# A change to a kernel

A Trainium2 kernel in Tile. Each change is traced through the code before it is run; then its result is given, and at the end why.

## The inputs

From the reference program:

~~~python
D_MODEL = 1024
BATCH = 1
SEQ = 256
DEPTH = 2
GRID_W = 64
EPS = 1e-6
NA_HEADS = 8
NA_HEAD_DIM = 64
NA_WIN_R = 8
NA_WIN_C = 16
NA_QCOLS = 16
NA_KCOLS = 2 * NA_WIN_C
GLA_HEADS = 4
GLA_DK = 64
GLA_DV = 128
GLA_GATE_RANK = 16
GLA_GATE_TAU = 16.0
GLA_CHUNK = 64
MLA_HEADS = 4
MLA_Q_RANK = 256
MLA_KV_RANK = 256
MLA_NOPE = 128
MLA_ROPE = 64
MLA_V = 128
MLA_QBLOCK = 128
ROPE_THETA = 10000.0
D_FF = 2816
N_BRANCH = 3
NA_W = NA_HEADS * NA_HEAD_DIM
GLA_QK_W = GLA_HEADS * GLA_DK
GLA_V_W = GLA_HEADS * GLA_DV
MLA_QK_HEAD = MLA_NOPE + MLA_ROPE
MLA_V_W = MLA_HEADS * MLA_V
IN_SPLITS = (NA_W, NA_W, NA_W,
             GLA_QK_W, GLA_QK_W, GLA_V_W, GLA_V_W, GLA_GATE_RANK, GLA_GATE_RANK,
             MLA_Q_RANK, MLA_KV_RANK, MLA_ROPE,
             N_BRANCH * D_MODEL)
D_IN = 6752
kernel_name = "hybrid_na_gla_mla_macaron_encoder"
~~~

The reference program's inputs, by name, type and shape:

~~~text
x: float32 [1, 256, 1024]
ffn1_norm: float32 [2, 1024]
ffn1_w1: float32 [2, 1024, 2816]
ffn1_w3: float32 [2, 1024, 2816]
ffn1_w2: float32 [2, 2816, 1024]
mix_norm: float32 [2, 1024]
w_in: float32 [2, 1024, 6752]
na_q_norm: float32 [2, 64]
na_k_norm: float32 [2, 64]
na_rpb: float32 [2, 8, 15, 31]
gla_gf_up: float32 [2, 16, 256]
gla_gf_bias: float32 [2, 256]
gla_gb_up: float32 [2, 16, 256]
gla_gb_bias: float32 [2, 256]
gla_out_norm: float32 [2, 128]
mla_cq_norm: float32 [2, 256]
mla_ckv_norm: float32 [2, 256]
mla_w_uq: float32 [2, 256, 768]
mla_w_ukv: float32 [2, 256, 1024]
mla_q_norm: float32 [2, 192]
mla_k_norm: float32 [2, 192]
w_br_na: float32 [2, 512, 1024]
w_br_gla: float32 [2, 512, 1024]
w_br_mla: float32 [2, 512, 1024]
w_out: float32 [2, 1024, 1024]
ffn2_norm: float32 [2, 1024]
ffn2_w1: float32 [2, 1024, 2816]
ffn2_w3: float32 [2, 1024, 2816]
ffn2_w2: float32 [2, 2816, 1024]
~~~

## The kernel

This version passes the check below. Parts that the changes do not touch are left out, as marked.

~~~python
import numpy as np
import concourse.bass as bass
import concourse.tile as tile
from concourse import mybir
F32 = mybir.dt.float32
F32R = mybir.dt.float32r
BF = mybir.dt.bfloat16
I32 = mybir.dt.int32
AF = mybir.ActivationFunctionType
ALU = mybir.AluOpType
AX = mybir.AxisListType
DEPTH = 2
D = 1024
SEQ = 256
DFF = 2816
NCH = DFF // 256
NB = DFF // 128
EPS = 1e-6
GATE0 = 416
GATEN = 408
SPLIT_AHEAD = 2
RAW_BUFS = 3
HL_BUFS = 4
S2_BUFS = 31
FIRST_R = 2
ROW = {}
_o = 0
for _n, _w in (("gn", 128), ("qn", 192), ("kn", 192), ("cq", 256), ("ckv", 256)):
    ROW[_n] = (_o, _o + _w)
    _o += _w
ROWN = _o
COL = {"naq": 0, "nak": 1, "gf": 2, "gb": 4}
COLN = 6
class Task:
    def __init__(self, gen, wait):
        self.gen, self.wait, self.done = gen, wait, False
def body(tc, T):
    nc = tc.nc
    from contextlib import ExitStack
    ctx = ExitStack()
    with ctx:
        ctx.enter_context(tc.manual_schedule())
        cst = ctx.enter_context(tc.tile_pool(name="cst", bufs=1))
        wp = ctx.enter_context(tc.tile_pool(name="wp", bufs=1))
        sp = ctx.enter_context(tc.tile_pool(name="sp", bufs=1))
        sm = ctx.enter_context(tc.tile_pool(name="sm", bufs=1))
        pp = ctx.enter_context(tc.tile_pool(name="pp", bufs=1, space=bass.MemoryType.PSUM))
        PE, ACT, DVE, POOL = nc.tensor, nc.scalar, nc.vector, nc.gpsimd
        def s2(shape=(128, 512), dt=F32):
            return sp.tile(list(shape), dt, name="s2", tag="s2", bufs=S2_BUFS)
        def small(n, dt=F32, tag="sm", bufs=24):
            return sm.tile([128, n], dt, name=tag, tag=tag, bufs=bufs)
        def bank(tag, bufs):
            return pp.tile([128, 512], F32, name=tag, tag=tag, bufs=bufs)
        acc_t = lambda: bank("acc", 4)
        tr_t = lambda: bank("ta", 4)
        at_t = lambda: bank("ta", 4)
        units = []
        for l in range(DEPTH):
            W = T["layers"][l]
            for c in range(NB):
                units.append((W["f1_w13"][c], 2048))
            for u in range(NCH):
                units.append((W["f1_w2"][u], 2048))
            def add(nm):
                for kh in range(2):
                    units.append((W["in_" + nm][kh], 2048))
            add("m")
            add("gr")
            add("r")
            units.append((W["uq"], 1536))
            add("nv")
            add("nq")
            units.append((W["ukv"], 2048))
            add("gv")
            add("nk")
            for j in range(2):
                units.append((W["in_qk"][j], 2048))
            for g in range(4):
                for kh in range(2):
                    units.append((W["in_g"][g, kh], 4 * GATEN))
            for h in range(2):
                for kh in range(2):
                    units.append((W["in_late"][h, kh], 2048))
            for b in ("na", "mla", "gla"):
                for h in range(2):
                    units.append((W["br_" + b][h], 2048))
            for u in range(4):
                units.append((W["out"][u], 2048))
            for c in range(NB):
                units.append((W["f2_w13"][c], 2048))
            for u in range(NCH):
                units.append((W["f2_w2"][u], 2048))
        NU = len(units)
        raws, hls = {}, {}
        st = {"dma": 0, "hi": 0, "lo": 0, "next": 0}
        def dma_to(i):
            while st["dma"] <= min(i, NU - 1):
                j = st["dma"]
                ap, F = units[j]
                r = wp.tile([128, 2048], F32, name="raw", tag="raw", bufs=RAW_BUFS)
                if j == 0:
                    for q in range(4):
                        nc.sync.dma_start(out=r[:, q * 512:q * 512 + 512], in_=ap[:, q * 512:q * 512 + 512])
                else:
                    nc.sync.dma_start(out=r[:, :F], in_=ap)
                raws[j] = r
                st["dma"] += 1
        def half(p):
            j, h = divmod(p, 2)
            F = units[j][1]
            return j, h, slice(h * F // 2, (h + 1) * F // 2)
        def emit_hi():
            j, h, sl = half(st["hi"])
            dma_to(j)
            if h == 0:
                hls[j] = wp.tile([128, 2, 2048], F32R, name="hl", tag="hl", bufs=HL_BUFS)
            ACT.activation(out=hls[j][:, 0, sl], in_=raws[j][:, sl], func=AF.Copy)
            st["hi"] += 1
        def emit_lo():
            j, h, sl = half(st["lo"])
            hl, r = hls[j], raws[j]
            DVE.tensor_tensor(out=hl[:, 1, sl], in0=r[:, sl], in1=hl[:, 0, sl].bitcast(F32), op=ALU.subtract)
            st["lo"] += 1
            if h == 1:
                del raws[j]
                dma_to(j + RAW_BUFS)
        def split_to(n):
            n = min(n, 2 * NU)
            while st["lo"] < n:
                if st["hi"] == st["lo"]:
                    emit_hi()
                emit_lo()
        def unit():
            i = st["next"]
            st["next"] += 1
            split_to(2 * i + 3)
            return hls[i]
        def fill():
            lim = 2 * min(st["next"] + SPLIT_AHEAD, NU)
            while st["lo"] < st["hi"]:
                emit_lo()
            for _ in range(2 if st["hi"] < lim - 1 else 1):
                if st["hi"] < lim:
                    emit_hi()
        tasks = []
        def step(tk):
            try:
                tk.wait = next(tk.gen) or 1
            except StopIteration:
                tk.done = True
                tasks.remove(tk)
        def tick(fill_last=False):
            if not fill_last:
                fill()
            for tk in list(tasks):
                if tk.done:
                    continue
                tk.wait -= 1
                if tk.wait <= 0:
                    step(tk)
            if fill_last:
                fill()
        def spawn(gen, wait=1):
            tk = Task(gen, wait)
            tasks.append(tk)
            return tk
        def finish(tk):
            while not tk.done:
                step(tk)
        x = cst.tile([128, 2, D], F32, name="x")
        idt = cst.tile([128, 128], F32, name="idt")
        xT = cst.tile([128, 2, 2, 8, 128], F32R, name="xT")
        gates = cst.tile([128, 2, 2048], F32, name="gates")
        rope = cst.tile([128, 2, 2, 64], F32, name="rope")
        am = cst.tile([128, 64], I32, name="am")
        aT = [cst.tile([128, 2, 2, 128], F32, name=f"aT{t}") for t in range(2)]
        gcol = cst.tile([128, 8], F32, name="gcol")
        mhalf = cst.tile([128, 16], F32, name="mhalf")
        ones = cst.tile([128, 1], F32, name="ones")
        zT = cst.tile([32, 2, 256], F32R, name="zT")
        def load_consts():
            nc.sync.dma_start(out=rope, in_=T["rope"])
            nc.sync.dma_start(out=am, in_=T["am"])
            for t in range(2):
                POOL.memset(aT[t], 0.0)
        def load_gain(ap):
            g = small(8, tag="gain", bufs=2)
            nc.sync.dma_start(out=g, in_=ap)
            return g
        params = {}
        def load_params(l):
            W = T["layers"][l]
            row = sp.tile([128, ROWN], F32, name="row", tag="row", bufs=1)
            nc.sync.dma_start(out=row, in_=W["row"].partition_broadcast(128))
            col = sp.tile([128, COLN], F32, name="col", tag="col", bufs=2)
            nc.sync.dma_start(out=col, in_=W["col"])
            gup = sp.tile([32, 512], F32, name="gup", tag="gup", bufs=1)
            nc.sync.dma_start(out=gup, in_=W["gup"])
            params[l] = (row, col, gup)
        def junk(n):
            return sp.tile([128, 512], BF, name="junk", tag="junk", bufs=1)[:, :n]
        def split_bank(ps, hi, lo, n=512):
            ACT.activation(out=hi, in_=ps, func=AF.Copy)
            DVE.tensor_tensor(out=lo, in0=ps, in1=hi.bitcast(F32), op=ALU.subtract)
        rs_x = {}
        rs_sq, rs_b, ss_x = {}, {}, {}
        def xdst(t, h):
            return [xT[:, t, w, 4 * h:4 * h + 4, :].rearrange("p k n -> p (k n)") for w in range(2)]
        def norm_task(t, h, G):
            sl = slice(h * 512, h * 512 + 512)
            if h == 0:
                ss_x[t] = small(2)
            yield 1
            ps = tr_t()
            for k in range(4):
                PE.transpose(ps[:, k * 128:(k + 1) * 128], x[:, t, h * 512 + k * 128:h * 512 + k * 128 + 128], idt)
            for k in range(4):
                kk = 4 * h + k
                ACT.activation(out=xT[:, t, 0, kk, :], in_=ps[:, k * 128:(k + 1) * 128], func=AF.Copy,
                               scale=G[:, kk:kk + 1])
            for k in range(4):
                kk = 4 * h + k
                DVE.scalar_tensor_tensor(out=xT[:, t, 1, kk, :], in0=ps[:, k * 128:(k + 1) * 128],
                                         scalar=G[:, kk:kk + 1], in1=xT[:, t, 0, kk, :].bitcast(F32),
                                         op0=ALU.mult, op1=ALU.subtract)
            ACT.activation(out=junk(512), in_=x[:, t, sl], func=AF.Square, accum_out=ss_x[t][:, h:h + 1])
            if h == 1:
                rs_tk[t] = spawn(rs_task(t))
        rs_tk = {}
        def rs_task(t):
            ss = ss_x[t]
            DVE.tensor_tensor(out=ss[:, 0:1], in0=ss[:, 0:1], in1=ss[:, 1:2], op=ALU.add)
            r = rs_x[t] = small(1)
            DVE.tensor_scalar(ss[:, 1:2], ss[:, 0:1], 1.0 / D, EPS, op0=ALU.mult, op1=ALU.add)
            POOL.tensor_tensor(out=r, in0=ss[:, 1:2], in1=mhalf[:, 0:1], op=ALU.pow)
            yield 1
            for count in (64, 256):
                q = rs_sq[t, count] = small(1)
                DVE.tensor_scalar(q, r, r, 1.0 / count, op0=ALU.mult, op1=ALU.mult)
        def rs_ready():
            for t in range(2):
                finish(rs_tk[t])
        def rs_bcast():
            rs_ready()
            ps = tr_t()
            for t in range(2):
                PE.transpose(ps[:, t * 128:t * 128 + 128], rs_x[t].to_broadcast([128, 128]), idt)
            o = rs_b["x"] = sp.tile([128, 256], F32, name="rsb", tag="rsb", bufs=1)
            ACT.activation(out=o, in_=ps[:, :256], func=AF.Copy)
        def start_first():
            POOL.memset(mhalf, -0.5)
            POOL.memset(ones, 1.0)
            ACT.activation(out=junk(1), in_=ones, func=AF.Copy)
            nc.scalar.dma_start(out=gcol, in_=T["gcol"])
            nc.gpsimd.dma_start(out=idt, in_=T["ident"])
            xr = [s2((128, 2, 256)) for _ in range(4)]
            for j in range(2):
                raws[j] = wp.tile([128, 2048], F32, name="raw", tag="raw", bufs=RAW_BUFS)
            for q in range(4):
                sl = slice(q * 512, q * 512 + 512)
                nc.sync.dma_start(out=xr[q], in_=T["xT"][:, 2 * q:2 * q + 2, :])
                nc.sync.dma_start(out=raws[0][:, sl], in_=units[0][0][:, sl])
            for p in range(2):
                sl = slice(p * 1024, p * 1024 + 1024)
                nc.sync.dma_start(out=raws[1][:, sl], in_=units[1][0][:, sl])
            st["dma"] = 2
            hl = hls[0] = wp.tile([128, 2, 2048], F32R, name="hl", tag="hl", bufs=HL_BUFS)
# ... lines 269 to 272 left out
            def part(acc, hl, ks, b):
                o = acc[b][:, :256].rearrange("p (t n) -> p t n", t=2)
                for k in ks:
                    a = k * 256 + b * 128
                    mm(o, hl[:, 0, a:a + 128], xT[:, :, 0, k, :], k == 0, False)
                    mm(o, hl[:, 0, a:a + 128], xT[:, :, 1, k, :], False, False)
                    mm(o, hl[:, 1, a:a + 128], xT[:, :, 0, k, :], False, k == 7)
            accs = [[at_t(), at_t()], [acc_t(), acc_t()]]
            raw0 = raws[0]
            for q in range(4):
                sl = slice(q * 512, q * 512 + 512)
                ks = (2 * q, 2 * q + 1)
                for k in ks:
                    ACT.activation(out=xT[:, :, 0, k, :], in_=xr[q][:, k % 2, :].rearrange("p (t n) -> p t n", t=2),
                                   func=AF.Copy, scale=gcol[:, k:k + 1])
                ACT.activation(out=hl[:, 0, sl], in_=raw0[:, sl], func=AF.Copy)
                for k in ks:
                    DVE.scalar_tensor_tensor(out=xT[:, :, 1, k, :],
                                             in0=xr[q][:, k % 2, :].rearrange("p (t n) -> p t n", t=2),
                                             scalar=gcol[:, k:k + 1], in1=xT[:, :, 0, k, :].bitcast(F32),
                                             op0=ALU.mult, op1=ALU.subtract)
                DVE.tensor_tensor(out=hl[:, 1, sl], in0=raw0[:, sl], in1=hl[:, 0, sl].bitcast(F32), op=ALU.subtract)
                for b in range(2):
                    part(accs[0], hl, ks, b)
            st["next"] = 2
            for p in range(2):
                split_to(3 + p)
                for b in range(2):
                    part(accs[1], hls[1], range(4 * p, 4 * p + 4), b)
                if p == 0:
                    split_to(4)
            split_to(6)
            for t in range(2):
                ss_x[t] = small(2)
                for h in range(2):
                    ACT.activation(out=junk(512), in_=x[:, t, h * 512:h * 512 + 512], func=AF.Square,
                                   accum_out=ss_x[t][:, h:h + 1])
            for t in range(2):
                rs_tk[t] = run(rs_task(t))
                step(rs_tk[t])
            return accs
        def X(hl, k, t):
            return xT[:, t, hl, k, :]
        def mm(out, lhsT, rhs, start, stop):
            PE.matmul(out=out, lhsT=lhsT, rhs=rhs, start=start, stop=stop, skip_group_check=True)
        def burst(acc, lh, hl, ks, t, N, start, stop, k0=0):
            n = len(ks)
            for i, k in enumerate(ks):
                a, b = (i + k0) * N, (i + k0 + 1) * N
                mm(acc, lh(0, k, t), hl[:, 0, a:b], start and i == 0, False)
                mm(acc, lh(0, k, t), hl[:, 1, a:b], False, False)
                mm(acc, lh(1, k, t), hl[:, 0, a:b], False, stop and i == n - 1)
        def run(g):
            return spawn(g)
        def drain(f, t, acc):
            g = f(t, acc)
            if g is None:
                return None
            return run(g)
        def dense8(N, evac, pre=None, between=None):
            tks = []
            if pre is not None:
                ua, ub = unit(), unit()
                for t in range(2):
                    for h in range(2):
                        finish(pre[t, h])
                    acc = acc_t()
                    burst(acc[:, :N], X, ua, range(4), t, N, True, False)
                    tick(t == 0)
                    burst(acc[:, :N], X, ub, range(4, 8), t, N, False, True)
                    tks.append(drain(evac, t, acc))
                    tick()
                return tks
            accs = [acc_t(), acc_t()]
            for kh in range(2):
                u = unit()
                for t in range(2):
                    if kh == 0 and between:
                        between(t)
                    burst(accs[t][:, :N], X, u, range(4 * kh, 4 * kh + 4), t, N, kh == 0, kh == 1)
                    if kh:
                        tks.append(drain(evac, t, accs[t]))
                    tick()
            return tks
        def wide_out(first, lhs, nu, done):
            accs = {}
            hold = []
            for u in range(nu):
                hl = unit()
                if u >= nu - 2:
                    hold.append((u, hl))
                    continue
                for t in range(2):
                    if u == 0:
                        accs[t] = (acc_t(), acc_t())
                    wide_burst(accs[t], lhs, u, hl, t, u == 0, False)
                    tick()
            for t in range(2):
                for h in range(2):
                    for u, hl in hold:
                        for kk in range(2):
                            a = kk * 1024 + h * 512
                            mm(accs[t][h], lhs(0, u, kk, t), hl[:, 0, a:a + 512], False, False)
                            mm(accs[t][h], lhs(0, u, kk, t), hl[:, 1, a:a + 512], False, False)
                            mm(accs[t][h], lhs(1, u, kk, t), hl[:, 0, a:a + 512], False, u == nu - 1 and kk == 1)
                    done(t, h, accs[t][h])
                    tick(True)
        def wide_burst(acc, lhs, u, hl, t, start, stop):
            for kk in range(2):
                s, e = start and kk == 0, stop and kk == 1
                for w in range(2):
                    for h in range(2):
                        mm(acc[h], lhs(0, u, kk, t), hl[:, w, kk * 1024 + h * 512:kk * 1024 + h * 512 + 512],
                           s and w == 0, False)
                for h in range(2):
                    mm(acc[h], lhs(1, u, kk, t), hl[:, 0, kk * 1024 + h * 512:kk * 1024 + h * 512 + 512], False, e)
        def ffn(norms, after, prefetch, first=None, out=None):
            uT = {}
            def tform(i, hl, t):
                acc = acc_t()
                burst(acc[:, :256], X, hl, range(8), t, 256, True, True)
                s = s2((128, 128))
                if not rs_tk[t].done and t not in rs_x:
                    step(rs_tk[t])
                ACT.activation(out=s, in_=acc[:, :128], func=AF.Silu, scale=rs_x[t])
                DVE.scalar_tensor_tensor(out=s, in0=acc[:, 128:256], scalar=rs_x[t], in1=s,
                                         op0=ALU.mult, op1=ALU.mult)
                return s
            def tr_task(us):
                ps = tr_t().rearrange("p (k t n) -> p k t n", k=2, t=2)
                for t in range(2):
                    for i in range(2):
                        PE.transpose(ps[:, i, t, :], us[i, t], idt)
                for i in range(2):
                    o = uT[i] = s2((128, 2, 256), F32R)
                    split_bank(ps[:, i].rearrange("p t n -> p (t n)"), o[:, 0, :], o[:, 1, :])
                return
                yield
            def fdrain(i, a, b=None):
                g = s2((128, 2, 256))
                rb = rs_b["x"]
                if b is None:
                    for j in range(2):
                        ACT.activation(out=g[:, j, :], in_=a[j][:, 256:], func=AF.Copy)
                        DVE.tensor_tensor(out=g[:, j, :], in0=a[j][:, :256], in1=g[:, j, :], op=ALU.add)
                    POOL.tensor_tensor(out=g, in0=g, in1=rb[:, None, :].to_broadcast([128, 2, 256]), op=ALU.mult)
                    yield 1
                else:
                    DVE.tensor_tensor(out=g[:, 0, :], in0=a, in1=rb, op=ALU.mult)
                    DVE.tensor_tensor(out=g[:, 1, :], in0=b, in1=rb, op=ALU.mult)
                ACT.activation(out=g[:, 0, :], in_=g[:, 0, :], func=AF.Silu)
                yield 1
                DVE.tensor_tensor(out=g[:, 0, :], in0=g[:, 0, :], in1=g[:, 1, :], op=ALU.mult)
                o = uT[i] = s2((128, 2, 256), F32R)
                ACT.activation(out=o[:, 0, :], in_=g[:, 0, :], func=AF.Copy)
                yield 1
                DVE.tensor_tensor(out=o[:, 1, :], in0=g[:, 0, :], in1=o[:, 0, :].bitcast(F32), op=ALU.subtract)
            def fform(i):
                hl = unit()
                acc = [(at_t() if first is not None and i == 3 else acc_t()) for _ in range(2)]
                for b in range(2):
                    o = acc[b].rearrange("p (w t n) -> p w t n", w=2, t=2)
                    for k in range(8):
                        a = k * 256 + b * 128
                        both = xT[:, :, :, k, :].rearrange("p t w n -> p w t n")
                        mm(o, hl[:, 0, a:a + 128], both, k == 0, False)
                        mm(o[:, 0], hl[:, 1, a:a + 128], xT[:, :, 0, k, :], False, k == 7)
                    if b == 0:
                        tick()
                if i == (FIRST_R if first is not None else 2):
                    rs_bcast()
                    if first is not None:
                        for j in range(2):
                            drains[j] = run(fdrain(j, first[j][0][:, :256], first[j][1][:, :256]))
                        for j, a in held:
                            drains[j] = run(fdrain(j, a))
                if "x" in rs_b:
                    drains[i] = run(fdrain(i, acc))
                else:
                    held.append((i, acc))
                tick()
            us, drains, held = {}, {}, []
            if first is None:
                h2 = [unit(), unit()]
                for t in range(2):
                    finish(norms[t, 0])
                    finish(norms[t, 1])
                    for i in range(2):
                        us[i, t] = tform(i, h2[i], t)
                        tick(t == 0)
                utr = spawn(tr_task(us), 2)
            for i in range(2, NB):
                fform(i)
                if i == 4:
                    prefetch()
                    if first is not None:
                        load_consts()
                    if first is None:
                        finish(utr)
            def lhs(hl, u, kk, t):
                if 2 * u + kk in drains:
                    finish(drains.pop(2 * u + kk))
                return uT[2 * u + kk][:, hl, t * 128:t * 128 + 128]
            def done(t, h, acc):
                w = 512 if out is None else 256
                for a in range(0, 512, w):
                    sl = slice(h * 512 + a, h * 512 + a + w)
                    DVE.scalar_tensor_tensor(out=x[:, t, sl], in0=acc[:, a:a + w], scalar=0.5, in1=x[:, t, sl],
                                             op0=ALU.mult, op1=ALU.add)
                    if out is not None:
                        nc.sync.dma_start(out=out[t * 128:(t + 1) * 128, sl], in_=x[:, t, sl])
                if out is None:
                    after(t, h)
            wide_out(True, lhs, NCH, done)
        def mixer(l, norms, after, prefetch):
            W = T["layers"][l]
            row, col, gup = params.pop(l)
            R = {k: row[:, a:b] for k, (a, b) in ROW.items()}
            gqk_na = small(1)
            DVE.scalar_tensor_tensor(out=gqk_na, in0=col[:, 0:1], scalar=0.125, in1=col[:, 1:2],
                                     op0=ALU.mult, op1=ALU.mult)
            sg, cn, rl, nqk, nav, gvt, ssr = {}, {}, {}, {}, {}, {}, {}
            def pow_(ss, n):
                r = small(n)
                POOL.tensor_tensor(out=r[:, :n], in0=ss[:, :n], in1=mhalf[:, :n], op=ALU.pow)
                return r
            def mean(ss, n, count, t=None):
                DVE.tensor_scalar(ss[:, :n], ss[:, :n], 1.0 / count if t is None else rs_sq[t, count], EPS,
                                  op0=ALU.mult, op1=ALU.add)
            def ev_gr(t, acc):
                s = sg[t] = s2()
                ACT.activation(out=s, in_=acc, func=AF.Silu, scale=rs_x[t])
                POOL.tensor_tensor(out=s.rearrange("p (h v) -> p h v", h=4),
                                   in0=s.rearrange("p (h v) -> p h v", h=4),
                                   in1=R["gn"][:, None, :].to_broadcast([128, 4, 128]), op=ALU.mult)
            def ev_m(t, acc):
                ss = small(2)
                for j in range(2):
                    ACT.activation(out=junk(256), in_=acc[:, j * 256:j * 256 + 256], func=AF.Square,
                                   accum_out=ss[:, j:j + 1])
                mean(ss, 2, 256, t)
# ... lines 514 to 516 left out
                c = cn[t] = s2()
                for j, nm in enumerate(("cq", "ckv")):
                    sl = slice(j * 256, j * 256 + 256)
                    DVE.scalar_tensor_tensor(out=c[:, sl], in0=acc[:, sl], scalar=r[:, j:j + 1], in1=R[nm],
                                             op0=ALU.mult, op1=ALU.mult)
            cT = {}
            def c_task(deps):
                for d in deps:
                    finish(d)
                yield 1
                for j in range(2):
                    ps = tr_t().rearrange("p (k t n) -> p k t n", k=2, t=2)
                    for t in range(2):
                        for k in range(2):
                            PE.transpose(ps[:, k, t, :], cn[t][:, j * 256 + k * 128:j * 256 + k * 128 + 128], idt)
                    hi, lo = s2(dt=F32R), s2(dt=F32R)
                    split_bank(ps.rearrange("p k t n -> p (k t n)"), hi, lo)
                    cT[j] = (hi, lo)
                    yield 1
            def ev_r(t, acc):
                r = rl[t] = small(96, tag="rl", bufs=2)
                DVE.tensor_scalar(r, acc[:, :96], rs_x[t], None, op0=ALU.mult)
                ACT.activation(out=gates[:, t, :GATE0], in_=acc[:, 96:512], func=AF.Copy, scale=rs_x[t])
                ssr[t] = small(1)
                ACT.activation(out=junk(64), in_=r[:, :64], func=AF.Square, accum_out=ssr[t])
            def ev_g(g):
                def f(t, acc):
                    a = GATE0 + g * GATEN
                    ACT.activation(out=gates[:, t, a:a + GATEN], in_=acc[:, :GATEN], func=AF.Copy, scale=rs_x[t])
                return f
# ... lines 547 to 561 left out
            def ev_copy(dst):
                def f(t, acc):
                    dst[t] = s2()
                    ACT.activation(out=dst[t], in_=acc, func=AF.Copy, scale=rs_x[t])
                return f
            def ev_v(t, acc):
                v = s2()
                ACT.activation(out=v, in_=acc, func=AF.Copy, scale=rs_x[t])
                yield 3
                for j in range(4):
                    if t == 0:
                        nav[j] = s2()
                    k0 = min(max(16 * j - 8, 0), 32)
                    for r in range(2):
                        nc.sync.dma_start(out=nav[j][64 * t + 32 * r:64 * t + 32 * r + 32, :],
                                            in_=v[64 * r + k0:64 * r + k0 + 32, :])
            yT = {}
            def normalise(P, sums):
                rs = small(2)
                DVE.reciprocal(rs, sums)
                for t in range(2):
                    (POOL if t else DVE).tensor_scalar(P[:, t, :], P[:, t, :], rs[:, t:t + 1], None, op0=ALU.mult)
            def p_trans(P):
                ps = tr_t().rearrange("p (b t n) -> p b t n", b=2, t=2)
                for t in range(2):
                    for b in range(2):
                        PE.transpose(ps[:, b, t, :], P[:, t, b * 128:b * 128 + 128], idt)
                hi, lo = s2((128, 2, 256), F32R), s2((128, 2, 256), F32R)
                split_bank(ps.rearrange("p b t n -> p b (t n)"), hi, lo)
                return hi, lo
            def ysplit(ps, key, j):
                hi, lo = s2(dt=F32R), s2(dt=F32R)
                split_bank(ps, hi, lo)
                yT[key, j] = (hi, lo)
            def four(src, base):
                ps = tr_t().rearrange("p (k t n) -> p k t n", k=2, t=2)
                for t in range(2):
                    for k in range(2):
                        a = base + k * 128
                        PE.transpose(ps[:, k, t, :], src[t][:, a:a + 128], idt)
                return ps.rearrange("p k t n -> p k (t n)")
            naT = {}
            def na_tr(nm, deps):
                for d in deps:
                    finish(d)
                yield 1
                for j in range(2):
                    ps = four([nqk[nm, 0], nqk[nm, 1]], j * 256)
                    o = naT[nm, j] = s2((128, 2, 256))
                    if nm == "q":
                        ACT.activation(out=o.rearrange("p k (c r) -> p k r c", r=4),
                                       in_=ps.rearrange("p k (r c) -> p k r c", r=4), func=AF.Copy, scale=gqk_na)
                    else:
                        DVE.tensor_copy(o, ps)
                    yield 1
            def na_chain(deps):
                for d in deps:
                    finish(d)
                bias = {}
                def bias_load(p):
                    if p < 4:
                        bias[p] = s2((128, 2, 2, 128))
                        nc.sync.dma_start(out=bias[p], in_=W["bias"][p])
# ... lines 625 to 627 left out
                for i in range(4 + 2):
                    if i < 4:
                        bias_load(i + 1)
                        q, k = naT["q", i // 2], naT["k", i // 2]
                        ps = [at_t()[:, :256].rearrange("p (g n) -> p g n", g=2) for _ in range(2)]
                        for g in range(2):
                            for s in range(2):
                                r = slice(s * 64, s * 64 + 64)
                                for jj in range(2):
                                    j = 2 * g + jj
                                    k0 = min(max(16 * j - 8, 0), 32)
                                    kj = k[r, i % 2, :].rearrange("p (r c) -> p r c", r=4)[:, :, k0:k0 + 32]
                                    o = ps[s][jj * 64:jj * 64 + 64, g, :].rearrange("p (r c) -> p r c", r=4)
                                    mm(o, q[r, i % 2, j * 64:j * 64 + 64], kj, True, True)
                        m, sm_ = small(4), small(4)
                        P = s2((128, 2, 2, 128))
# ... lines 644 to 651 left out
                        for s in range(2):
                            for g in range(2):
                                e = slice(2 * s + g, 2 * s + g + 1)
                                ACT.activation(out=P[:, s, g, :], in_=P[:, s, g, :], func=AF.Exp,
                                               bias=m[:, e], accum_out=sm_[:, e])
                    yield 1
                    if i >= 2:
                        p = i - 2
                        ps = at_t()
                        PT = PTs.pop(p)
                        for j in range(4):
                            for s in range(2):
                                h = 2 * p + s
                                o = ps[s * 64:s * 64 + 64, :256].rearrange("p (r c) -> p c r", r=4)
                                mm(o[:, 16 * j:16 * j + 16, :], nav[j][:, h * 64:h * 64 + 64],
                                   PT[:, s, j // 2, (j % 2) * 64:(j % 2) * 64 + 64], True, True)
                        if p % 2 == 0:
                            yT["na", p // 2] = (s2(dt=F32R), s2(dt=F32R))
                        hi, lo = yT["na", p // 2]
                        sl = slice((p % 2) * 256, (p % 2) * 256 + 256)
                        split_bank(ps[:, :256], hi[:, sl], lo[:, sl])
                    if i < 4:
                        rs = small(4)
                        DVE.reciprocal(rs, sums[i])
                        P4 = Ps[i].rearrange("p s g n -> p (s g) n")
                        POOL.tensor_tensor(out=P4, in0=P4, in1=rs[:, :, None].to_broadcast([128, 4, 128]), op=ALU.mult)
                    if 1 <= i < 5:
                        P = Ps.pop(i - 1)
                        ps = tr_t().rearrange("p (s g n) -> p s g n", s=2, g=2)
                        for s in range(2):
                            for g in range(2):
                                PE.transpose(ps[:, s, g, :], P[:, s, g, :], idt)
                        PT = PTs[i - 1] = s2((128, 2, 2, 128))
                        if i % 2:
                            ACT.activation(out=PT, in_=ps, func=AF.Copy)
                        else:
                            DVE.tensor_copy(PT, ps)
                    yield 1
            mq, mk, mv, mr = {}, {}, {}, {}
            def ev_uq(t, accs):
                ss = small(4)
                for h in range(4):
                    a = accs[h // 2]
                    ACT.activation(out=junk(192), in_=a[:, (h % 2) * 192:(h % 2) * 192 + 192], func=AF.Square,
                                   accum_out=ss[:, h:h + 1])
# ... lines 697 to 701 left out
                for h in range(4):
                    a, o = accs[h // 2], (h % 2) * 192
                    DVE.scalar_tensor_tensor(out=mq[t][:, h * 128:h * 128 + 128], in0=a[:, o:o + 128],
                                             scalar=r[:, h:h + 1], in1=R["qn"][:, :128], op0=ALU.mult, op1=ALU.mult)
                    DVE.scalar_tensor_tensor(out=mr[t][:, h, :], in0=a[:, o + 128:o + 192],
                                             scalar=r[:, h:h + 1], in1=R["qn"][:, 128:], op0=ALU.mult, op1=ALU.mult)
            def ev_ukv(t, accs):
                ss = small(4)
                for h in range(4):
                    a = accs[h // 2]
                    ACT.activation(out=junk(128), in_=a[:, (h % 2) * 256:(h % 2) * 256 + 128], func=AF.Square,
                                   accum_out=ss[:, h:h + 1])
# ... lines 714 to 717 left out
                for j in range(2):
                    v = accs[j].rearrange("p (h n) -> p h n", h=2)[:, :, 128:]
                    vh, vl = (a.rearrange("p (h n) -> p h n", h=4)[:, 2 * j:2 * j + 2, :] for a in mv[t])
                    ACT.activation(out=vh, in_=v, func=AF.Copy)
# ... lines 722 to 724 left out
                for h in range(4):
                    a, o = accs[h // 2], (h % 2) * 256
                    DVE.scalar_tensor_tensor(out=mk[t][:, h * 128:h * 128 + 128], in0=a[:, o:o + 128],
                                             scalar=r[:, h:h + 1], in1=R["kn"][:, :128], op0=ALU.mult, op1=ALU.mult)
                    DVE.scalar_tensor_tensor(out=mr[t][:, 4 + h, :], in0=rl[t][:, :64],
                                             scalar=r[:, h:h + 1], in1=R["kn"][:, 128:], op0=ALU.mult, op1=ALU.mult)
            def up_proj(j, N, ev, tks):
                hl = unit()
                def go(t):
                    accs = [at_t(), at_t()]
                    for c in range(2):
                        acc = accs[c]
                        for k in range(2):
                            a, b = k * 2 * N + c * N, k * 2 * N + c * N + N
# ... lines 739 to 742 left out
                            mm(acc[:, :N], xl, hl[:, 0, a:b], False, k == 1)
                    tks.append(drain(ev, t, accs))
                    tick()
                return go
            mT = {}
            def mla_chain(deps):
                for d in deps:
                    finish(d)
                tms = []
                for t in range(2):
                    r8 = mr[t]
                    tm = s2((128, 8, 64))
                    tms.append(tm)
                    sn = rope[:, t, 1, :]
                    POOL.tensor_tensor(out=tm[:, :, :32], in0=r8[:, :, 32:],
                                       in1=sn[:, None, :32].to_broadcast([128, 8, 32]), op=ALU.mult)
                    POOL.tensor_tensor(out=tm[:, :, 32:], in0=r8[:, :, :32],
                                       in1=sn[:, None, 32:].to_broadcast([128, 8, 32]), op=ALU.mult)
                yield 1
# ... lines 762 to 773 left out
                for nm in ("q", "k"):
                    ps = four(mrf, 0 if nm == "q" else 256)
                    hi, lo = mT[nm, "r"] = s2((128, 2, 256), F32R), s2((128, 2, 256), F32R)
                    split_bank(ps, hi, lo)
# ... lines 778 to 780 left out
                for i in range(2 + 2):
                    if i < 2:
                        ps = [at_t().rearrange("p (t n) -> p t n", t=2) for _ in range(2)]
                        for t in range(2):
                            tt = slice(t * 128, t * 128 + 128)
# ... lines 786 to 802 left out
                        for s in range(2):
                            h = 2 * i + s
                            P = Ps[h] = s2((128, 2, 256))
# ... lines 806 to 810 left out
                    if i >= 2:
                        p = i - 2
                        ps = at_t().rearrange("p (k n) -> p k n", k=2)
                        for s in range(2):
                            h = 2 * p + s
                            PT = PTs.pop(h)
# ... lines 817 to 888 left out
            def gla_chain(deps):
# ... lines 890 to 922 left out
                S = {}
# ... lines 924 to 1018 left out
            def sig_task():
                for q in range(4):
                    for t in range(2):
                        sl = slice(q * 512, q * 512 + 512)
                        ACT.activation(out=gates[:, t, sl], in_=gates[:, t, sl], func=AF.Sigmoid)
                        yield 1
            sig_tk = spawn(sig_task())
            late = {}
            def ev_late(h):
                def f(t, acc):
                    late[h, t] = s2()
                    ACT.activation(out=late[h, t], in_=acc, func=AF.Sigmoid, scale=rs_x[t])
                return f
# ... lines 1032 to 1056 left out
            def mix_task(h, t):
                m = mixed.pop((h, t))
                ps = tr_t()
                for k in range(4):
                    PE.transpose(ps[:, k * 128:k * 128 + 128], m[:, k * 128:k * 128 + 128], idt)
                split_bank(ps, *xdst(t, h))
                return
                yield
# ... lines 1065 to 1069 left out
            branch(2, "gla")
            def lhs(hl, u, kk, t):
                finish(mt[u // 2, t])
                return X(hl, 2 * u + kk, t)
            def done(t, h, acc):
                sl = slice(h * 512, h * 512 + 512)
                DVE.tensor_tensor(out=x[:, t, sl], in0=acc, in1=x[:, t, sl], op=ALU.add)
                after(t, h)
            wide_out(True, lhs, 4, done)
        def spawner(ap, into, params_of=None):
            G = []
            def f(t, h):
                into[t, h] = spawn(norm_task(t, h, G[0]), 1)
            def prefetch():
                G.append(load_gain(ap))
                if params_of is not None:
                    load_params(params_of)
            return f, prefetch
        first = start_first()
        n = None
        for l in range(DEPTH):
            W = T["layers"][l]
# ... lines 1092 to 1099 left out
def _tok(a):
    return np.ascontiguousarray(a)
def _k4(w):
    n = w.shape[1]
    return _tok(w.reshape(2, 4, 128, n).transpose(0, 2, 1, 3).reshape(2, 128, 4 * n))
def _kt(w, kk):
    k, n = w.shape
    return _tok(w.reshape(k // (128 * kk), kk, 128, n).transpose(0, 2, 1, 3).reshape(k // (128 * kk), 128, kk * n))
def _rel_index():
    j, q, p = np.arange(4)[:, None, None], np.arange(64)[:, None], np.arange(128)
    r, c = q % 4, 16 * j + q // 4
    k0 = np.clip(16 * j - 8, 0, 32)
    kr, kc = p // 32, k0 + p % 32
    c0 = np.clip(c - 8, 0, 48)
    ok = (kc >= c0) & (kc < c0 + 16)
    dr = np.broadcast_to(kr - r + 7, ok.shape)
    dc = np.clip(kc - c + 15, 0, 30)
    return dr, dc, ok
def _rope():
    half = 32
    import jax
    import jax.numpy as jnp
    with jax.default_device(jax.devices("cpu")[0]):
        inv = 10000.0 ** (-jnp.arange(half, dtype=jnp.float32) / half)
        ang = jnp.arange(SEQ, dtype=jnp.float32)[:, None] * inv[None, :]
        cos, sin = np.asarray(jnp.cos(ang)), np.asarray(jnp.sin(ang))
    a = np.stack([np.concatenate([cos, cos], 1), np.concatenate([-sin, sin], 1)], 1)
    return _tok(a.reshape(2, 128, 2, 64).transpose(1, 0, 2, 3)).astype(np.float32)
def layout(inp):
    A = {}
# ... lines 1130 to 1137 left out
    for l in range(DEPTH):
# ... lines 1139 to 1172 left out
        col[:, 0] = np.tile(inp["na_q_norm"][l], 2)
        col[:, 1] = np.tile(inp["na_k_norm"][l], 2)
# ... lines 1175 to 1184 left out
_OUTS = [((1, SEQ, D), "float32")]
def kernel(**inputs):
# ... lines 1187 to 1190 left out
    T = {"layers": [{} for _ in range(DEPTH)]}
    for name, a in arrays.items():
        ap = nc.dram_tensor("in_" + name, a.shape, mybir.dt.from_np(a.dtype), kind="ExternalInput").ap()
# ... lines 1194 to 1197 left out
    T["out"] = nc.dram_tensor("out_x", (SEQ, D), F32, kind="ExternalOutput").ap()
# ... lines 1199 to 1203 left out
~~~

## The check

Each version is built for the chip and then run in the instruction-level simulator with its race detector on. The run must end, and the outputs must be finite and agree with the reference within bounds. A version can fail by a data race, a semaphore race, a deadlock, NaN or inf, wrong values, a read of memory that it has not written, or a refusal by the build. The simulator fills memory that was never written with NaN and refuses most reads of bytes that still belong to an earlier tile. Tile gives a tile its slot at its first write; tiles of one tag take their slots in the order in which the code first writes them, while other ready work may be reordered; a deadlock over slots is found when the kernel is built. The race detector takes semaphore waits and drains, with what follows from them, as order. Queue order serves between TensorE's matmuls and transposes, except in the row-tile case below; on another engine it does not order a compute instruction's write after an earlier compute instruction's read, whatever the distance. It also counts as data races, when nothing orders them, two engines on one PSUM bank and 32-partition quadrant, reads included; two matmuls from different row tiles of one tiling mode into one bank and quadrant; and two Pool instructions in which different Q7 cores both read or both write the same 16 partitions, the cores being counted from each operand's start partition. A wait on an engine's compute instruction covers its earlier compute instructions. Most reads of SBUF or PSUM bytes last written under another tensor's name are refused, padding included.

## Change 1, to the kernel above

~~~diff
--- before.py
+++ after.py
@@ -315,6 +315,19 @@
             return xT[:, t, hl, k, :]
         def mm(out, lhsT, rhs, start, stop):
             PE.matmul(out=out, lhsT=lhsT, rhs=rhs, start=start, stop=stop, skip_group_check=True)
+        rows = (slice(0, 64), slice(64, 128))
+        def duo(P, Q, between=None):
+            def half(op, r, first, last):
+                out, lhsT, rhs, start, stop = op
+                mm(out, lhsT[rows[r]], rhs[rows[r]], start and first, stop and last)
+            for p, q in zip(P, Q):
+                half(p, 0, True, False)
+                half(q, 1, True, False)
+            if between is not None:
+                between()
+            for p, q in zip(P, Q):
+                half(p, 1, False, True)
+                half(q, 0, False, True)
         def burst(acc, lh, hl, ks, t, N, start, stop, k0=0):
             n = len(ks)
             for i, k in enumerate(ks):
@@ -362,11 +375,11 @@
                 if u >= nu - 2:
                     hold.append((u, hl))
                     continue
-                for t in range(2):
-                    if u == 0:
+                if u == 0:
+                    for t in range(2):
                         accs[t] = (acc_t(), acc_t())
-                    wide_burst(accs[t], lhs, u, hl, t, u == 0, False)
-                    tick()
+                duo(*(wide_burst(accs[t], lhs, u, hl, t, u == 0, False) for t in range(2)), between=tick)
+                tick()
             for t in range(2):
                 for h in range(2):
                     for u, hl in hold:
@@ -378,14 +391,17 @@
                     done(t, h, accs[t][h])
                     tick(True)
         def wide_burst(acc, lhs, u, hl, t, start, stop):
+            ops = []
             for kk in range(2):
                 s, e = start and kk == 0, stop and kk == 1
                 for w in range(2):
                     for h in range(2):
-                        mm(acc[h], lhs(0, u, kk, t), hl[:, w, kk * 1024 + h * 512:kk * 1024 + h * 512 + 512],
-                           s and w == 0, False)
+                        ops.append((acc[h], lhs(0, u, kk, t), hl[:, w, kk * 1024 + h * 512:kk * 1024 + h * 512 + 512],
+                                    s and w == 0, False))
                 for h in range(2):
-                    mm(acc[h], lhs(1, u, kk, t), hl[:, 0, kk * 1024 + h * 512:kk * 1024 + h * 512 + 512], False, e)
+                    ops.append((acc[h], lhs(1, u, kk, t), hl[:, 0, kk * 1024 + h * 512:kk * 1024 + h * 512 + 512],
+                                False, e))
+            return ops
         def ffn(norms, after, prefetch, first=None, out=None):
             uT = {}
             def tform(i, hl, t):
@@ -430,15 +446,15 @@
             def fform(i):
                 hl = unit()
                 acc = [(at_t() if first is not None and i == 3 else acc_t()) for _ in range(2)]
+                ops = [[], []]
                 for b in range(2):
                     o = acc[b].rearrange("p (w t n) -> p w t n", w=2, t=2)
                     for k in range(8):
                         a = k * 256 + b * 128
                         both = xT[:, :, :, k, :].rearrange("p t w n -> p w t n")
-                        mm(o, hl[:, 0, a:a + 128], both, k == 0, False)
-                        mm(o[:, 0], hl[:, 1, a:a + 128], xT[:, :, 0, k, :], False, k == 7)
-                    if b == 0:
-                        tick()
+                        ops[b].append((o, hl[:, 0, a:a + 128], both, k == 0, False))
+                        ops[b].append((o[:, 0], hl[:, 1, a:a + 128], xT[:, :, 0, k, :], False, k == 7))
+                duo(*ops, between=tick)
                 if i == (FIRST_R if first is not None else 2):
                     rs_bcast()
                     if first is not None:
~~~

### Trace

1. The diff, hunk by hunk.
   - Hunk 1 adds `rows` and `duo`. Each matmul becomes two, on partitions 0:64 and 64:128 of `lhsT` and `rhs`, into the same `out`. It touches the start/stop flags and the PE row tile.
   - Hunk 2, `wide_out`: four `acc` tiles are created at `u == 0`. The bursts of t=0 and t=1 go through `duo`, with one `tick` between the passes and one after.
   - Hunk 3, `wide_burst`: it returns 12 ops and issues nothing. The `lhs(...)` calls now run before any matmul of the unit.
   - Hunk 4, `fform`: the 16 ops for `acc[0]` and the 16 for `acc[1]` go through `duo`. The `tick` moves from between the banks to between the passes.

2. Are the new operands legal? In `fform`, `lhsT` is `hl[0:64, 0, a:a+128]` or the same at 64:128, float32r. `rhs` is `both[0:64]` or `both[64:128]`, 512 moving elements. Both start at the same partition, 0 or 64. The output starts at PSUM partition 0, spans 128 partitions and is at most 512 fp32 wide. The Trainium skill, "TensorE: Matmul & The Clock Gate", says the tile position must match the operands' start partitions, at 0/32/64/96; these do. The inner `half` is local to `duo`, so `emit_hi` and `emit_lo` still see the outer one. Whether float32r has a further limit under row tiling, the Trainium skill does not say.

3. Are the sums right if the matmuls take effect in issue order? Take `fform`, `acc[0]` as P. Pass 1, op 0: `half(p, 0, True, False)` has `start and first` true and writes all 512 columns with rows 0:64 of k=0. Ops 1 to 15 have start False and add. Pass 2 has `first` False throughout, so nothing clears the bank again, and rows 64:128 are added for all 16 ops. Q does the same with the halves swapped; its op 0 carries start through `half(q, 1, True, False)`. In `wide_burst` at u=0, ops 0 and 1 (kk=0, w=0, h=0 and 1) carry start, one per bank. At u=1 and u=8 all flags are False. The unchanged hold loop (u=9, 10) sets stop. Every contraction row is counted once, with one start per bank, so the arithmetic is intact.

4. Do the `acc` slots (4 bufs) still cycle? `start_first` holds two `acc` and two `ta` tiles. `fform(2)` takes the other two `acc` slots, now both first written before its middle `tick`. `run(fdrain(i, acc))` followed by the closing `tick()` steps the drain, and its first segment holds every read of `a[j]`. So `fform(4)` finds the slots that `first[1]` held, and `fform(21)` finds those of i=19, with their reads already emitted. `wide_out` at u=0 first writes `accs[0][0]`, `accs[1][0]`, `accs[0][1]`, `accs[1][1]` and needs all four slots. These belong to i=20 and i=21, both read by the end of `fform(21)`. No cycle forms in `ffn`. For the mixer's `wide_out` the last `acc` readers sit in `branch`, which is left out.

5. Does the moved `tick` disturb `hl` (4 bufs)? In `fform(2)` of the first FFN, `unit()` sets `next` to 3 and calls `split_to(7)`. The middle `fill` has `lim` = 10 and emits hi halves 7 and 8. Half 8 opens unit 4 in the slot of unit 0, whose matmuls were issued in `start_first`. Unit 2, still to be read by pass 2, keeps its own slot. On any trip `fill` reaches at most unit i+2, so it cannot claim the slot in use. Tick counts stay at two per `fform` and two per unit of `wide_out`.

6. Does the earlier `lhs` evaluation read too soon? `lhs` calls `finish(drains.pop(...))` or `finish(mt[u // 2, t])` before returning the view, so the writes of `uT` and `xT` are emitted ahead of all matmuls of that unit. At u=8 it needs `uT[16]` and `uT[17]`, drained several ticks before. Writer precedes reader in every case.

7. Which row tiles write which bank? Trace `fform(2)`, with A = `acc[0]` and B = `acc[1]`, all four quadrants of each.
   - Pass 1: op 0 rows 0:64 into A, op 0 rows 64:128 into B, and so on to op 15 rows 0:64 into A, op 15 rows 64:128 into B. Within the pass each bank has one row tile.
   - `between()` is `tick`.
   - Pass 2: `half(p, 1, False, True)` writes A from rows 64:128, and `half(q, 0, False, True)` writes B from rows 0:64.
   On the PE queue, op 15 of pass 1 into B from rows 64:128 has a single matmul between it and op 0 of pass 2 into B from rows 0:64. Both have K=64 and an output that spans 128 partitions, so the tiling mode is the same, the row tiles differ, and bank and quadrants coincide. The same pair exists for A.

8. Does anything order those pairs beyond the queue? Tile gives two TensorE instructions queue order only, and the check rejects queue order across row tiles. A semaphore wait on PE that follows from pass 1, or an explicit drain, would be needed. The middle `tick` of `fform(2)` emits two `ACT.activation` copies from `emit_hi` and the last step of `rs_task`, which is `DVE.tensor_scalar` into `rs_sq`. None is a PE instruction, and none reads A or B. Pass 2 reads `hls[2]` and `xT`, the tiles pass 1 has already waited for, so it gains no wait that derives from pass 1. The Trainium skill, "PSUM — Partial Sum Buffer", states that different row tiles cannot access one bank at the same time, that software must synchronise them, and that such writes raise the collision error. `skip_group_check=True` adds no wait. The pair stays unordered, which the detector counts as a data race.

9. Remaining places. `wide_out` repeats the pattern for `accs[0][h]` (rows 0:64, then 64:128) and `accs[1][h]` (reverse). It also occurs across units: pass 2 of u ends with rows 64:128 into `accs[0][1]`, and pass 1 of u+1 writes it from rows 0:64. The hold loop uses full 128-row matmuls, a different tiling mode. These sites come after `fform(2)` in program order.

10. Weighing. Steps 2 to 6 find no printed cause for refusal, deadlock, stale read or wrong sums; float32r under row tiling and the unseen `branch` readers remain possible but unsupported causes. Steps 7 and 8 find a conflict that does not depend on schedule: two row tiles of one mode write one bank with only queue order between them, first in `fform(2)` of layer 0. The version should build and then be stopped by the race detector on that PSUM bank.

Verdict before the run: it fails with a data race (chance of passing: 8 in 100).

### Result

The version failed with a data race.

~~~text
PsumBankConflict: PSUM bank conflict (core 0): PE WRITE(acc_272) and the earlier PE WRITE(acc_272) both use PSUM bank 6, partitions 0-31, and nothing orders them: the earlier instruction is PE instruction #127 and engine PE is only synchronized with PE instructions through #0. PSUM collision: two Tensor Engine matmuls from different row tiles (stationary operands at SBUF partitions 0 and 64, tiling mode 64x128) write the same PSUM bank quadrant (partitions 0-127 and 0-127) without ordering. The PE array runs different row tiles of one tiling mode concurrently; on trn2 this is NRT error 1004 (PSUM_COLLISION) at 4 or more fp32 columns per matmul and silently wrong sums at 1-2 columns.
Prior Instruction I-304 :  PE Matmult out=[dt.float32@acc_272_set:[[512, 128], [1, 256]]] in=[dt.float32r@xT_74_set+896:[[4096, 64], [2048, 2], [1, 128]], dt.float32r@hl_244_set+3840:[[4096, 64], [1, 128]]] start_tensor_calc=False stop_tensor_calc=False tile_size=(64, 128) tile_position=(0, 0) 
Current Instruction I-317 :  PE Matmult out=[dt.float32@acc_272_set:[[512, 128], [1, 512]]] in=[dt.float32r@xT_74_set+262144:[[4096, 64], [1024, 2], [2048, 2], [1, 128]], dt.float32r@hl_244_set+262144:[[4096, 64], [1, 128]]] start_tensor_calc=False stop_tensor_calc=False tile_size=(64, 128) tile_position=(64, 0) 
~~~

## Trying a fix

Steps 7 and 8 found it: acc_272 is A of `fform(2)`; I-304 is its last rows 0:64 write, I-317 its first rows 64:128 write, with PE synchronised only through #0. The repair needs a wait deriving from pass 1 or an explicit drain between the passes, plus step 9's cross-unit cure, since all eight banks are taken.

~~~diff
--- before.py
+++ after.py
@@ -317,16 +317,18 @@
             PE.matmul(out=out, lhsT=lhsT, rhs=rhs, start=start, stop=stop, skip_group_check=True)
         rows = (slice(0, 64), slice(64, 128))
-        def duo(P, Q, between=None):
+        def duo(P, Q, banks, between=None, r0=0):
             def half(op, r, first, last):
                 out, lhsT, rhs, start, stop = op
                 mm(out, lhsT[rows[r]], rhs[rows[r]], start and first, stop and last)
             for p, q in zip(P, Q):
-                half(p, 0, True, False)
-                half(q, 1, True, False)
+                half(p, r0, True, False)
+                half(q, 1 - r0, True, False)
             if between is not None:
                 between()
+            for b in banks:
+                ACT.activation(out=junk(1), in_=b[:, 0:1], func=AF.Copy)
             for p, q in zip(P, Q):
-                half(p, 1, False, True)
-                half(q, 0, False, True)
+                half(p, 1 - r0, False, True)
+                half(q, r0, False, True)
         def burst(acc, lh, hl, ks, t, N, start, stop, k0=0):
             n = len(ks)
@@ -379,5 +381,6 @@
                     for t in range(2):
                         accs[t] = (acc_t(), acc_t())
-                duo(*(wide_burst(accs[t], lhs, u, hl, t, u == 0, False) for t in range(2)), between=tick)
+                duo(*(wide_burst(accs[t], lhs, u, hl, t, u == 0, False) for t in range(2)),
+                    accs[0] + accs[1], between=tick, r0=u % 2)
                 tick()
             for t in range(2):
@@ -455,5 +458,5 @@
                         ops[b].append((o, hl[:, 0, a:a + 128], both, k == 0, False))
                         ops[b].append((o[:, 0], hl[:, 1, a:a + 128], xT[:, :, 0, k, :], False, k == 7))
-                duo(*ops, between=tick)
+                duo(*ops, acc, between=tick)
                 if i == (FIRST_R if first is not None else 2):
                     rs_bcast()
~~~

Each ACT copy of column 0 waits for its bank's last pass 1 matmul, and that bank's first pass 2 matmul overwrites the column, so it waits for the copy. Alternating `r0` makes a unit of `wide_out` open each bank with the row tile that closed it. `junk` adds no space. The risks are a refused read of an unfinished accumulation group and a fault in left-out `branch` lines; both seem less likely than a pass. Chance of passing: 77 in 100.

The patched version passed the check.

The run confirms that the ACT copies order pass 2 behind pass 1 in each bank; no chip ran it. The patch cures the fault and keeps the row-tile pairs. PE gives up running on from pass 1 into pass 2. The alternation of `r0` was not tested alone. One correction: "overwrites the column" is wrong. That matmul has start False in pass 2 and adds to it, and the write still has to wait for the copy.

## Why change 1 failed

The rule, from the message and the Trainium skill, "PSUM — Partial Sum Buffer", is that different row tiles of one tiling mode writing one bank and quadrant need explicit synchronisation. The original's 128-row `mm` calls here used one row tile, so queue order was enough. A chip would be harmed too: that page reports error 1004 at four or more columns (chip not run).

The trace in hindsight. Steps 7 and 8 decided it. Step 7 spelled out bank B; the message names A, which it listed as "The same pair" and which comes first.

Step 2, "`rhs` is `both[0:64]` or `both[64:128]`, 512 moving elements", holds for only 8 of the 16 ops. The other 8 move `xT[:, :, 0, k, :]`, 256 elements. Their `lhsT` is `hl[:, 1, a:a + 128]`, so step 2's "`hl[0:64, 0, a:a+128]`" also holds for only 8.

Step 9, "ends with rows 64:128 into `accs[0][1]`", is one matmul off: the last is rows 0:64 into `accs[1][1]`. The conflict stands.

The build accepted float32r with 64-row tiles, and the patched version met no slot deadlock, which settles the doubts of steps 2 and 4. For the mixer's `wide_out`, step 4 rested on the left-out `branch` lines.

To carry over. When a change makes matmuls from different row tiles of one tiling mode write one PSUM bank and quadrant, list the row tile of each successive write per bank and quadrant, across loop trips too. Wherever the row tile changes, look for a semaphore wait on PE that follows from the earlier matmul, or an explicit drain of PE between the two.
